# A change to a kernel

A Trainium2 kernel in Tile. Each change is traced through the code before it is run; then its result is given, and at the end why.

## The inputs

From the reference program:

~~~python
D_MODEL = 1024
BATCH = 1
SEQ = 512
DEPTH = 4
N_MIXERS = 3
GRID_W = 64
EPS = 1e-6
CONV_WIDTH = 31
NAT_HEADS = 16
NAT_HEAD_DIM = D_MODEL // NAT_HEADS
NAT_MAX_KH = 8
NAT_KW = 16
RET_HEADS = 4
RET_KEY_DIM = D_MODEL // RET_HEADS
RET_VAL_DIM = 2 * RET_KEY_DIM
RET_CHUNK = 128
RET_ROPE_BASE = 10000.0
FFN_DIM = ((8 * D_MODEL // 3 + 127) // 128) * 128
FFN_CONV_WIDTH = 3
N_CONV_LAYERS = (DEPTH + 2) // 3
N_NAT_LAYERS = (DEPTH + 1) // 3
N_RET_LAYERS = DEPTH // 3
kernel_name = 'hybrid_conv_nat_retention_encoder'
_drawn_inputs = setup_inputs
def setup_inputs(seed: int = 0) -> dict:
    key = jax.random.key(seed)
    ks = iter(jax.random.split(key, 32))
    f32 = jnp.float32
    D = D_MODEL
    def nrm(shape, scale):
        return jax.random.normal(next(ks), shape, f32) * scale
    def gain(shape):
        return 1.0 + nrm(shape, 0.02)
    ret_in = 2 * RET_HEADS * RET_KEY_DIM + 2 * RET_HEADS * RET_VAL_DIM
    hv = RET_HEADS * RET_VAL_DIM
    decay_base = 5.0 + jnp.arange(RET_HEADS, dtype=f32)
    return {
        'x': nrm((BATCH, SEQ, D), 1.0),
        'norm1_g': gain((DEPTH, D)),
        'norm2_g': gain((DEPTH, D)),
        'conv_w_in': nrm((N_CONV_LAYERS, D, 2 * D), D ** -0.5),
        'conv_b_in': nrm((N_CONV_LAYERS, 2 * D), 0.02),
        'conv_dw_w': nrm((N_CONV_LAYERS, CONV_WIDTH, D), CONV_WIDTH ** -0.5),
        'conv_dw_b': nrm((N_CONV_LAYERS, D), 0.02),
        'conv_ln_g': gain((N_CONV_LAYERS, D)),
        'conv_ln_b': nrm((N_CONV_LAYERS, D), 0.02),
        'conv_w_out': nrm((N_CONV_LAYERS, D, D), D ** -0.5),
        'nat_w_qkv': nrm((N_NAT_LAYERS, D, 3 * D), D ** -0.5),
        'nat_q_norm_g': gain((N_NAT_LAYERS, NAT_HEAD_DIM)),
        'nat_k_norm_g': gain((N_NAT_LAYERS, NAT_HEAD_DIM)),
        'nat_rpb': nrm((N_NAT_LAYERS, NAT_HEADS, 2 * NAT_MAX_KH - 1, 2 * NAT_KW - 1), 0.02),
        'nat_w_out': nrm((N_NAT_LAYERS, D, D), D ** -0.5),
        'ret_w_in': nrm((N_RET_LAYERS, D, ret_in), D ** -0.5),
        'ret_log2_inv_decay': decay_base[None, None, :] + nrm((N_RET_LAYERS, 2, RET_HEADS), 0.1),
        'ret_gn_g': gain((N_RET_LAYERS, hv)),
        'ret_w_out': nrm((N_RET_LAYERS, hv, D), hv ** -0.5),
        'ffn_w_up': nrm((DEPTH, D, 2 * FFN_DIM), D ** -0.5),
        'ffn_dw_w': nrm((DEPTH, FFN_CONV_WIDTH, 2 * FFN_DIM), FFN_CONV_WIDTH ** -0.5),
        'ffn_dw_b': nrm((DEPTH, 2 * FFN_DIM), 0.02),
        'ffn_w_down': nrm((DEPTH, FFN_DIM, D), FFN_DIM ** -0.5),
    }
def setup_inputs(seed=0):
    import zlib
    import numpy as np
    out = dict(_drawn_inputs(seed))
    spreads = {}
    factors = {'nat_q_norm_g': 8.0, 'nat_k_norm_g': 8.0, 'nat_rpb': 8.0, 'ret_gn_g': 6.624}
    for name, (base, spread) in spreads.items():
        noise = np.random.default_rng([zlib.crc32(name.encode()), seed]).standard_normal(out[name].shape)
        drawn = base * np.exp(spread * noise) if base else spread * noise
        out[name] = __import__('jax').numpy.asarray(drawn.astype(out[name].dtype))
    for name, factor in factors.items():
        out[name] = (out[name] * factor).astype(out[name].dtype)
    return out
~~~

## The kernel

This version passes the check below. Parts that the changes do not touch are left out, as marked.

~~~python
from contextlib import ExitStack, contextmanager
import concourse.bass as bass
import concourse.tile as tile
from concourse import mybir
from concourse.masks import make_identity
from concourse._compat import with_exitstack
F32 = mybir.dt.float32
F32R = mybir.dt.float32r
I32 = mybir.dt.int32
AF = mybir.ActivationFunctionType
ALU = mybir.AluOpType
AX = mybir.AxisListType
MUL, ADD, SUB = ALU.mult, ALU.add, ALU.subtract
PSUM = bass.MemoryType.PSUM
P = 128
T = 512
D = 1024
KD = D // P
DEPTH = 4
EPS = 1e-6
CW = 31
FT = 22
FC = 3
NH = 16
HD = 64
RH = 4
DTAB = 896
COLS = {}
_n = 0
for _name, _w in (
    ("n1g", 32), ("n2g", 32), ("cbin", 32), ("clg", 16), ("clb", 16), ("qg", 1), ("kg", 1), ("gng", 16), ("logd", 8),
    ("fdw", 4 * 44 * FC), ("fdb", 4 * 44), ("cwd", 2 * CW), ("cbd", 2),
):
    COLS[_name] = _n
    _n += _w
NPAR = _n
STAGES = None
PRE = True
HV = {0: (0, 256), 2: (256, 512), 4: (512, 1024)}
PF = (0,)
S2 = (2, 4, 2, 2)
GS = 2
NQK = 1
RW = "tile"
SH = 4
PH = 8
NQ = T // PH
QL = NQ + 4
SLOTS = ((1, 0, 0, 8), (0, 128, 0, 7), (4, 240, 1, 7), (2, 352, 0, 8), (3, 480, 0, 8))
GW = 608
NPS = (3, 5)
NTMP = 3
NE = 3
NO = 6
NBM = 2
NORM = "D"
NORDER = "p0 a0 p1 a1 p2 w0 a2 p3 a3 w12 w3".split()
NRAW = 2
HPO = 100000
NQZ = 2
BNG = ((0, 16, 16), (16, 28, 24), (28, 30, 30), (30, 31, 31), (31, 32, 32))
NWARM = 13
CD = 6
CORDER = (CD, 0, 1, 2, 3, 4, 5, 7)
CTAPS = (0, 3, 5, 5, 5, 5, 5, 3, 0, 0)
PARTS = ((0, 4), (4, 8))
PART_COL = (0, 2048)
REST = 16
SLOT_H = 4
NT_FFN = 7
NWS = 3
SCALED = (5, 7, 5, 5)
UPS = ((10, 12, 18, 19), (11, 13, 18, 19), (10, 12, 18, 19), (10, 12, 18, 19))
COMBO = (4, 5, 6, 7)
ACC = tuple(n for n in range(3, 2 * FT, 2) if n // 2 not in (8, 9, 16, 17))
@with_exitstack
def tile_trunk(
    ctx: ExitStack,
    tc: tile.TileContext,
    xT, par, cos, sin, nmask, rel,
    cw_in, cdw, cdb, cw_out, nat_qkv, rpb, nat_out,
    ret_qk, ret_v, ret_g, ret_out, f_up, f_us, f_down, f_rest,
    out,
):
    nc = tc.nc
    const = ctx.enter_context(tc.tile_pool(name="const", bufs=1))
    wraw = ctx.enter_context(tc.tile_pool(name="wraw", bufs=NRAW))
    whi = ctx.enter_context(tc.tile_pool(name="whi", bufs=3))
    wlo = ctx.enter_context(tc.tile_pool(name="wlo", bufs=3))
    small = ctx.enter_context(tc.tile_pool(name="small", bufs=6))
    uid = [0]
    def nm(s):
        uid[0] += 1
        return f"{s}{uid[0]}"
    cur = {}
    def stage_pools(st, tmps, na, nb):
        cur["t"] = st.enter_context(tc.tile_pool(name=nm("tmp"), bufs=tmps, reuse_waits=RW))
        cur["a"] = st.enter_context(tc.tile_pool(name=nm("psa"), bufs=na, space=PSUM, reuse_waits=RW))
        cur["b"] = cur["a"] if nb == 0 else st.enter_context(
            tc.tile_pool(name=nm("psb"), bufs=nb, space=PSUM, reuse_waits=RW))
    psa, psb = "a", "b"
    def bank(which):
        return cur[which].tile([P, T], F32, tag="ps", name=nm("ps"))
    def t512(dt=F32):
        return cur["t"].tile([P, T], dt, tag="t", name=nm("t"))
    def sm(w, dt=F32):
        if w <= 4:
            return small.tile([P, 4], dt, tag="s4", name=nm("sm"), bufs=24)[:, :w]
        if w <= 8:
            return small.tile([P, 8], dt, tag="s8", name=nm("sm"), bufs=8)[:, :w]
        return small.tile([P, 16], dt, tag="s16", name=nm("sm"), bufs=16)[:, :w]
    ident = const.tile([P, P], F32, tag="ident", name="ident")
    make_identity(nc, ident)
    zero = const.tile([P, 1], F32, tag="zero", name="zero")
    nc.vector.memset(zero, 0.0)
    epst = const.tile([P, 1], F32, tag="eps", name="epst")
    nc.vector.memset(epst, EPS)
    x = [const.tile([P, T], F32, tag=f"x{k}", name=f"x{k}") for k in range(KD)]
    xhi = [const.tile([P, T], F32R, tag=f"xh{k}", name=f"xh{k}") for k in range(KD)]
    xlo = [const.tile([P, T], F32R, tag=f"xl{k}", name=f"xl{k}") for k in range(KD)]
    pt = const.tile([P, NPAR], F32, tag="par", name="par")
    png = const.tile([P, 64], F32, tag="png", name="png")
    nc.scalar.dma_start(png, par[:, :64])
    def pc(name, i=0, w=1):
        c = COLS[name] + i
        if c < 64:
            return png[:, c:c + w]
        return pt[:, c:c + w]
    rstd_bc = const.tile([P, T], F32, tag="rbc", name="rstd_bc")
    sqacc = const.tile([P, T], F32, tag="sqacc", name="sqacc")
    rstd_col = const.tile([P, 4], F32, tag="rcol", name="rstd_col")
    def hp():
        return tc.high_priority(None if HPO < 0 else HPO) if HPO else ExitStack()
    def load_raw(src, n):
        raw = wraw.tile([P, D], F32, tag="wr", name=nm("wr"))
        state["load"] = nc.sync.dma_start(raw[:, :n], src)
        return raw
    def load_w(src, n, eng=nc.vector):
        return split_w(load_raw(src, n), n, eng)
    def split_w(raw, n, eng):
        hi = whi.tile([P, D], F32R, tag="wh", name=nm("wh"))
        lo = wlo.tile([P, D], F32R, tag="wl", name=nm("wl"))
        nc.scalar.copy(hi[:, :n], raw[:, :n])
        eng.tensor_tensor(lo[:, :n], raw[:, :n], hi[:, :n].bitcast(F32), SUB)
        return hi, lo
    def load_w_acc(src, n):
        raw = load_raw(src, n)
        hi = whi.tile([P, D], F32R, tag="wh", name=nm("wh"))
        lo = wlo.tile([P, D], F32R, tag="wl", name=nm("wl"))
        nc.scalar.copy(hi[:, :n], raw[:, :n])
        nc.scalar.activation(lo[:, :n], raw[:, :n], AF.Copy, scale=-1.0)
        nc.gpsimd.dma_start(lo[:, :n], src.bitcast(F32R), accum_op=ADD)
        return hi, lo
    def mm3(o, wh, wl, ah, al, first, last, free=False):
        nc.tensor.matmul(o, wh, ah, start=first, stop=False, skip_group_check=free)
        nc.tensor.matmul(o, wh, al, start=False, stop=False, skip_group_check=free)
        nc.tensor.matmul(o, wl, ah, start=False, stop=last, skip_group_check=free)
    def mm3s(o, wh, wl, ah, al, first, last):
        nc.tensor.matmul(o, ah, wh, start=first, stop=False)
        nc.tensor.matmul(o, ah, wl, start=False, stop=False)
        nc.tensor.matmul(o, al, wh, start=False, stop=last)
    def split(src, hi, lo, n=None):
        state["cast"] = nc.scalar.copy(hi, src)
        return nc.vector.tensor_tensor(lo, src, hi.bitcast(F32), SUB)
# ... lines 165 to 177 left out
    def rsqrt_act(var, w):
        v, q, y, a, r = sm(w), sm(w), sm(w), sm(w), sm(w)
        nc.vector.tensor_scalar(v, var, EPS, None, ADD)
        nc.scalar.activation(q, var, AF.Sqrt, bias=epst)
        state["sqrt"] = nc.scalar.activation(sm(1), q[:, :1], AF.Silu)
        nc.vector.reciprocal(y, q)
        nc.vector.scalar_tensor_tensor(a, y, -0.5, y, MUL, MUL)
        nc.vector.tensor_tensor(a, a, v, MUL)
        nc.vector.scalar_tensor_tensor(r, a, 1.5, y, ADD, MUL)
        return r
    def colsum(acc, ps):
        for b in range(4):
            nc.tensor.transpose(ps[:, b * P:(b + 1) * P], acc[:, b * P:(b + 1) * P], ident)
        c = sm(4)
        nc.vector.tensor_reduce(c, ps.rearrange("p (b f) -> p b f", b=4), AX.X, ADD)
        return c
    def bcast(col, ps):
        for b in range(4):
            nc.tensor.transpose(
                ps[:, b * P:(b + 1) * P], col[:, b:b + 1].broadcast_to([P, P]), ident)
    state = {"late": [], "squares": []}
    dram = ctx.enter_context(tc.tile_pool(name="dram", bufs=1, space=bass.MemoryType.DRAM))
    xd = [dram.tile([P, T], F32, tag=f"xd{k}", name=f"xd{k}") for k in range(KD)]
    @contextmanager
    def behind(*names):
        with ExitStack() as st:
            for n in names:
                st.enter_context(tc.issue_after(state[n].ins))
            yield
    def prep(k, gname, gi, perm=False, square=True, late=0):
        g = pc(gname, gi + k)
        src = x[k]
# ... lines 210 to 215 left out
        def low():
            nc.vector.scalar_tensor_tensor(ol, src, g, oh.bitcast(F32), MUL, SUB)
# ... lines 218 to 221 left out
        if late == 2:
            state["squares"].append(lambda: squares(k, src, perm, wait=True))
        elif square:
            squares(k, src, perm)
    def squares(k, src, perm=False, eng=None, wait=False):
        eng = eng or state.get("sq", nc.gpsimd)
        sq = t512() if k else sqacc
        nc.scalar.activation(sq.rearrange("p (c r) -> p r c", r=8) if perm else sq, src, AF.Square)
        if k == 0 and wait:
            state["wait"] = nc.gpsimd.tensor_copy(sm(1), xlo[KD - 1][:, :1].bitcast(F32))
        if k:
            with tc.issue_after(state["wait"].ins) if wait else ExitStack():
                eng.tensor_tensor(sqacc, sq, sqacc, ADD)
    def stats1(ps=None):
        ps = bank(psb) if ps is None else ps
        c = colsum(sqacc, ps)
        v = sm(4)
        nc.vector.tensor_scalar(v, c, 1.0 / D, EPS, MUL, ADD)
        r = rsqrt(v, 4)
        nc.vector.tensor_copy(rstd_col, r)
    def stats2(phased=None):
        ps = bank(psb)
        bcast(rstd_col, ps)
        nc.scalar.copy(rstd_bc, ps)
        if phased is not None:
            nc.scalar.copy(phased, ps.rearrange("p (q s) -> p s q", s=PH))
    def residual(k, ps, perm=False):
        if perm:
            state["res"] = nc.vector.tensor_tensor(
                x[k].rearrange("p (r c) -> p r c", r=8),
                ps.rearrange("p (c r) -> p r c", r=8),
                x[k].rearrange("p (r c) -> p r c", r=8), ADD)
        else:
            nc.vector.tensor_tensor(x[k], ps, x[k], ADD)
    def ffn(l, after):
        with ExitStack() as st:
            stage_pools(st, NT_FFN, 8, 0)
            hp = st.enter_context(tc.tile_pool(name=nm("ffn"), bufs=1, reuse_waits=RW))
            def up(n):
                c = n // 2 + FT * (n % 2)
                ps = bank(psa)
                acc = n in ACC
                wh, wl = load_w_acc(f_up[l, c], D) if acc else load_w(f_up[l, c], D)
                for k in range(KD):
                    s = slice(k * P, (k + 1) * P)
                    if acc:
                        nc.tensor.matmul(ps, wh[:, s], xhi[k], start=k == 0, stop=False)
                        nc.tensor.matmul(ps, wh[:, s], xlo[k], start=False, stop=False)
                    else:
                        mm3(ps, wh[:, s], wl[:, s], xhi[k], xlo[k], k == 0, k == KD - 1)
                for k in range(KD if acc else 0):
                    nc.tensor.matmul(ps, wl[:, k * P:(k + 1) * P], xhi[k], start=False, stop=k == KD - 1)
                if n == 3 and l == 1:
                    stats1(state["spare"])
                if n == S2[l]:
                    stats2()
                    scale_first()
                if n == SCALED[l] - 1:
                    scale_rest()
                return ps
            def scale_first():
                for k in range(KD):
                    nc.vector.scalar_tensor_tensor(
                        x[k], x[k], pc("n2g", l * 8 + k), rstd_bc, MUL, MUL)
            def scale_rest():
                for k in range(KD):
                    split(x[k], xhi[k], xlo[k])
            ch, cl = {}, {}
            def combos(p):
                e, o = x[2 * p], x[2 * p + 1]
                c = hp.tile([P, D], F32, tag="ws", name=nm("cx"), bufs=NWS)
                q = [c[:, i * 256:(i + 1) * 256] for i in range(4)]
                nc.vector.tensor_tensor(q[0], e[:, 256:], e[:, :256], SUB)
                nc.vector.tensor_tensor(q[1], o[:, :256], e[:, :256], SUB)
                nc.vector.scalar_tensor_tensor(q[2], o[:, :256], -1.0, q[0], MUL, SUB)
                nc.vector.scalar_tensor_tensor(q[3], q[2], -1.0, o[:, 256:], MUL, SUB)
                cl[p] = hp.tile([P, D], F32R, tag=f"cl{p}", name=nm("cl"))
                for k, h in ((2 * p, slice(0, T)), (2 * p + 1, slice(T, D))):
                    ch[k] = const.tile([P, T], F32R, tag=f"x{k}", name=nm("ch"))
                    split(c[:, h], ch[k], cl[p][:, h])
            def xblock(p, b):
                if b in (1, 2, 3):
                    k, c = 2 * p + (b > 1), slice(256 * (b % 2), 256 * (b % 2) + 256)
                    return xhi[k][:, c], xlo[k][:, c]
                i = {4: 0, 5: 1, 0: 2, 6: 3}[b]
                return (ch[2 * p + i // 2][:, i % 2 * 256:i % 2 * 256 + 256],
                        cl[p][:, i * 256:(i + 1) * 256])
            open_macro, ahead = [], {}
            def uprod(o, w, b, start, stop=True):
                for p in range(4):
                    s = slice(p * P, (p + 1) * P)
                    mm3(o, w[0][:, s], w[1][:, s], *xblock(p, b),
                        start and p == 0, stop and p == 3, True)
            def finish_up():
                if open_macro:
                    w, v, s12 = open_macro.pop()
                    uprod(v[:, :256], w["sg"], 2, False)
                    uprod(v[:, 256:], w["a12"], 3, True)
                    nc.vector.tensor_tensor(s12, v, s12, ADD)
            def up_macro(j):
                w = weights(*ahead.pop(j))
                xb, v = bank(psa), bank(psa)
                xc = xb[:, :256]
                s12, u2 = t512(), t512()
                uprod(xc, w["a11"], 1, True)
                nc.scalar.copy(s12[:, 256:], xc)
                uprod(v[:, 256:], w["a22"], 6, True)
                uprod(xc, w["s2"], 0, False)
                nc.scalar.copy(s12[:, :256], xc)
                uprod(v[:, :256], w["s1"], 4, True)
                uprod(xc, w["s3"], 5, False)
                finish_up()
# ... lines 334 to 339 left out
            def mid(j, pv, pg):
# ... lines 341 to 357 left out
                if j >= REST:
                    nc.vector.tensor_tensor(acc[0], acc[0], acc[1], MUL)
                    r = j - REST
                    if r % 3 == 0:
                        for h in "hl":
                            t = hp.tile([P, 7, 256], F32R, tag=f"H{h}{r // 3}", name=nm("H" + h))
# ... lines 364 to 368 left out
                if j % 2 == 0:
                    cur_f["F"] = hp.tile([P, 7, 256], F32, tag="F", name=nm("F"))
                F, b = cur_f["F"], 2 * (j % 2)
                nc.vector.tensor_tensor(F[:, b:b + 2, :].rearrange("p a b -> p (a b)"), acc[0], acc[1], MUL)
                if j % 2 == 0:
                    return
                nc.vector.tensor_tensor(
                    F[:, 4:6, :], F[:, 1:3, :], F[:, :1, :].broadcast_to([P, 2, 256]), SUB)
                nc.vector.scalar_tensor_tensor(F[:, 0, :], F[:, 2, :], -1.0, F[:, 4, :], MUL, SUB)
                nc.vector.scalar_tensor_tensor(F[:, 6, :], F[:, 0, :], -1.0, F[:, 3, :], MUL, SUB)
                hi = hp.tile([P, 7, 256], F32R, tag=f"Hh{p % SLOT_H}", name=nm("Hh"))
                lo = hp.tile([P, 7, 256], F32R, tag=f"Hl{p % SLOT_H}", name=nm("Hl"))
                split(F, hi, lo)
                H[p] = (hi, lo)
            def up_first():
                spare = bank(psa)
                pss, ws = [], []
                for n in range(2):
                    pss.append(bank(psa))
                    raw = load_raw(f_up[l, n * FT], D)
                    with behind("att") if l == 1 else ExitStack():
                        ws.append(split_w(raw, D, nc.gpsimd if n in PF and l != 1 else nc.vector))
                with tc.issue_after(state["res"].ins) if l == 1 else ExitStack():
                    while state["late"]:
                        state["late"].pop(0)()
                    while state["squares"]:
                        state["squares"].pop(0)()
                for k in range(KD):
                    s = slice(k * P, (k + 1) * P)
                    for ps, (wh, wl) in zip(pss, ws):
                        nc.tensor.matmul(ps, wh[:, s], xhi[k], start=k == 0, stop=False)
                        nc.tensor.matmul(ps, wl[:, s], xhi[k], start=False, stop=False)
                for k in range(KD):
                    s = slice(k * P, (k + 1) * P)
                    for ps, (wh, wl) in zip(pss, ws):
                        nc.tensor.matmul(ps, wh[:, s], xlo[k], start=False, stop=k == KD - 1)
                if l != 1:
                    stats1(spare)
                else:
                    state["spare"] = spare
                return pss
            def sums(src, gate=None):
                n = src.shape[-1] // 4
                r13 = hp.tile([P, D], F32, tag="ws", name=nm("ws"), bufs=NWS)
                sg = hp.tile([P, D], F32, tag="wq", name=nm("wq"))
                with tc.issue_after(gate.ins) if gate else ExitStack():
                    nc.sync.dma_start(
                        r13[:, :2 * n].rearrange("p (b n) -> p b n", b=2),
                        src[:, 2 * n:3 * n].unsqueeze(1).broadcast_to([P, 2, n]))
                    nc.gpsimd.dma_start(r13[:, :2 * n], src[:, :2 * n], accum_op=ADD)
                    nc.sync.dma_start(sg[:, n:2 * n], src[:, 3 * n:])
                return src, r13, sg
            def weights(src, r13, sg):
                n = src.shape[-1] // 4
                r1 = load_raw(src[:, :2 * n], 2 * n)
                w1 = split_w(r1, 2 * n, nc.vector)
                w13 = split_w(r13, 2 * n, nc.vector)
                r2 = r13[:, n:2 * n]
                nc.vector.tensor_tensor(r2, r2, r1[:, :n], ADD)
                h2 = hp.tile([P, T], F32R, tag="h2", name=nm("h2"))
                l2 = hp.tile([P, T], F32R, tag="l2", name=nm("l2"))
                split(r2, h2[:, :n], l2[:, :n])
                nc.vector.tensor_tensor(sg[:, :n], r2, sg[:, n:2 * n], ADD)
                h4 = hp.tile([P, D], F32R, tag="h4", name=nm("h4"))
                l4 = hp.tile([P, D], F32R, tag="l4", name=nm("l4"))
                split(sg[:, :2 * n], h4[:, :2 * n], l4[:, :2 * n])
                u = lambda w, b: (w[0][:, b * n:(b + 1) * n], w[1][:, b * n:(b + 1) * n])
                return {"a11": u(w1, 0), "a22": u(w1, 1), "s3": u(w13, 0), "s1": u(w13, 1),
                        "s2": u((h2, l2), 0), "sg": u((h4, l4), 0), "a12": u((h4, l4), 1)}
            def down_w(i, q, gate=None):
                p0, p1 = PARTS[q]
                c = PART_COL[q]
                return weights(*sums(f_down[l, i][:, c:c + 4 * (p1 - p0) * P], gate))
            def prod(o, w, q, b, start, stop=True, part=None):
                p0, p1 = PARTS[q]
                for p in part or range(p0, p1):
                    s = slice((p - p0) * P, (p - p0 + 1) * P)
                    hi, lo = H[p]
                    mm3(o, w[0][:, s], w[1][:, s], hi[:, b, :], lo[:, b, :],
                        start and p == p0, stop and p == p1 - 1, True)
            def down(q, first, late, filler):
                p0, p1 = PARTS[q]
                def finish(i, w, v, s12):
                    prod(v[:, :256], w["sg"], q, 2, False)
                    prod(v[:, 256:], w["a12"], q, 3, True)
                    nc.vector.tensor_tensor(s12, v, s12, ADD)
                    nc.gpsimd.dma_start(xd[2 * i + 1], s12, accum_op=ADD)
                prev = None
                for i in range(4):
                    w = down_w(i, q) if i else first
                    xb, v = bank(psa), bank(psa)
                    xc = xb[:, :256]
                    s12 = t512()
                    if i == 0:
                        prod(xc, w["a11"], q, 1, True, part=range(p0, p1 - 1))
                        prod(v[:, 256:], w["a22"], q, 6, True, part=range(p0, p1 - 1))
                    now = range(p1 - 1, p1) if i == 0 else None
                    prod(xc, w["a11"], q, 1, True, part=now)
                    nc.scalar.copy(s12[:, 256:], xc)
                    prod(v[:, 256:], w["a22"], q, 6, True, part=now)
                    prod(xc, w["s2"], q, 0, False)
                    nc.scalar.copy(s12[:, :256], xc)
                    prod(v[:, :256], w["s1"], q, 4, True)
                    prod(xc, w["s3"], q, 5, False)
                    u2 = t512()
                    nc.scalar.activation(u2.rearrange("p (h t) -> p h t", h=2),
                                         xc.unsqueeze(1).broadcast_to([P, 2, 256]), AF.Copy, scale=-1.0)
                    nc.vector.tensor_tensor(u2, u2, v, SUB)
                    nc.gpsimd.dma_start(xd[2 * i], u2, accum_op=ADD)
                    if prev:
                        finish(*prev)
                    prev = (i, w, v, s12)
                late()
                filler()
                finish(*prev)
            def down_rest():
                kn = FT - REST
                def term(ps, w, k, c=slice(0, T)):
                    s = slice(k * P, (k + 1) * P)
                    h, m = rest[REST + k]
                    mm3(ps[:, c], w[0][:, s], w[1][:, s], h[:, c], m[:, c], k == 0, k == kn - 1)
                load = lambda o: load_w(f_rest[l, o], kn * P)
                first = [(bank(psa), load(o)) for o in range(3)]
                for ps, w in first:
                    for k in range(kn - 1):
                        term(ps, w, k)
                for o in range(KD):
                    if o >= KD - 1 - (l == 1):
                        w = load(o)
                        for c in (slice(0, 256), slice(256, 512)):
                            ps = bank(psa)
                            for k in range(kn):
                                term(ps, w, k, c)
                            nc.vector.tensor_tensor(x[o][:, c], ps[:, c], x[o][:, c], ADD)
                            if l == DEPTH - 1:
                                store(o, c)
                        if l < DEPTH - 1:
                            after(o)
                        continue
                    if o < len(first):
                        ps, w = first[o]
                        term(ps, w, kn - 1)
                    else:
                        ps, w = bank(psa), load(o)
                        for k in range(kn):
                            term(ps, w, k)
                    residual(o, ps)
                    after(o)
            ups = up_first()
            for k in range(KD):
                nc.sync.dma_start(xd[k], x[k])
            done, n = 0, 2
            def mids(upto):
                nonlocal done
                while done < upto:
                    for _ in mid(done, ups[2 * done], ups[2 * done + 1]):
                        pass
                    done += 1
            def fetch_sums(j):
                if j in UPS[l] and j not in ahead:
                    ahead[j] = sums(f_us[l, UPS[l].index(j)], state["load"])
            def ups_of(j):
                nonlocal n
                fetch_sums(j + 1)
                if j in UPS[l] and n < 2 * j + 2:
                    ups.extend(up_macro(j))
                    n += 2
                while n < 2 * j + 2:
                    ups.append(up(n))
                    finish_up()
                    n += 1
                if j in COMBO:
                    combos(COMBO.index(j))
            starts = {2 * p1 + (l == 1 and q == 0): q for q, (_, p1) in enumerate(PARTS)}
            for j in range(1, FT):
                ups_of(j)
                w0 = down_w(0, starts[j], state["load"]) if j in starts else None
                if n > S2[l]:
                    mids(j)
                if w0:
                    down(starts[j], w0, lambda: mids(j + 1), lambda: ups_of(j + 1))
            mids(FT)
            for k in range(KD):
                x[k] = const.tile([P, T], F32, tag=f"x{k}", name=nm("x"))
                nc.gpsimd.dma_start(x[k], xd[k])
            state["sq"] = nc.vector
            down_rest()
            del state["sq"]
    def conv(j, after):
        with ExitStack() as st:
            stage_pools(st, 8, 4, 4)
            cp = st.enter_context(tc.tile_pool(name=nm("cv"), bufs=1, reuse_waits=RW))
            y = cp.tile([P, SH, D], F32, tag="y", name=nm("y"))
            bias = cp.tile([P, D], F32, tag="bias", name=nm("bias"))
            early = kind == "conv" and j == 0 and bool(first)
            if not early:
                nc.scalar.dma_start(bias, cdb[j])
            bst = cp.tile([P, SH, len(BNG), 6], F32, tag="bst", name=nm("bst"))
            rph = cp.tile([P, PH, NQ], F32, tag="rph", name=nm("rph"))
            with ExitStack() as s2:
                up = s2.enter_context(tc.tile_pool(name=nm("cvu"), bufs=1, reuse_waits=RW))
                dp = s2.enter_context(tc.tile_pool(name=nm("cvd"), bufs=2, reuse_waits=RW))
                us = [up.tile([P, PH, QL], F32, tag=f"u{i}", name=nm("u")) for i in range(2)]
                ud = up.tile([P, T + CW - 1], F32, tag="ud", name=nm("ud"))
                yd = up.tile([P, T], F32, tag="yd", name=nm("yd"))
                nc.vector.memset(ud[:, :CW // 2], 0.0)
                nc.vector.memset(ud[:, T + CW // 2:], 0.0)
                for u in us:
                    nc.vector.memset(u[:, :, :2], 0.0)
                    nc.vector.memset(u[:, :, QL - 2:], 0.0)
                def after_squares(ap):
                    nc.vector.tensor_copy(ap, sqacc[:, :1])
                def front(m):
                    where = psb if early and m == CD else psa
                    pa, pg = bank(where), bank(where)
                    ws = state.pop("first", None) if m == CD else None
                    if ws:
                        for k in range(KD):
                            s = slice(k * P, (k + 1) * P)
                            for ps, (wh, wl) in zip((pa, pg), ws):
                                mm3(ps, wh[:, s], wl[:, s], xhi[k], xlo[k], k == 0, k == KD - 1)
                        after_squares(bias[:, :1])
                        nc.scalar.dma_start(bias, cdb[j])
                        stats1()
                        stats2(rph)
                    else:
                        for (ps, c) in ((pg, m + 8), (pa, m)):
                            wh, wl = load_w(cw_in[j, c], D)
                            for k in range(KD):
                                s = slice(k * P, (k + 1) * P)
                                mm3(ps, wh[:, s], wl[:, s], xhi[k], xlo[k], k == 0, k == KD - 1)
                            if m == CD:
                                stats2(rph) if c == m else stats1()
                    ta, tg = t512(), t512()
                    rb = rstd_bc
                    if m != CD:
                        ta, tg = (t.rearrange("p (s q) -> p s q", s=PH) for t in (ta, tg))
                        pa, pg = (t.rearrange("p (q s) -> p s q", s=PH) for t in (pa, pg))
                        rb = rph
                    nc.vector.tensor_tensor(tg, pg, rb, MUL)
                    nc.scalar.activation(tg, tg, AF.Sigmoid, bias=pc("cbin", j * 16 + 8 + m))
                    nc.vector.tensor_tensor(ta, pa, rb, MUL)
                    if m == CD:
                        nc.vector.scalar_tensor_tensor(
                            ud[:, CW // 2:CW // 2 + T], ta, pc("cbin", j * 16 + m), tg, ADD, MUL)
# ... lines 614 to 617 left out
                    xf = dp.tile([P, PH, QL], F32, tag="xf", name=nm("xf"))
                    for b in range(PH):
                        nc.gpsimd.dma_start(xf[:, b, :], u[16 * b:16 * b + 16])
                    X = dp.tile([P, PH, 2, QL], F32R, tag="X", name=nm("X"), bufs=3)
# ... lines 622 to 632 left out
                            def half(ap, h, order):
                                return ap.rearrange(order + " -> p h q r", h=2, r=SH)[:, h]
# ... lines 635 to 644 left out
                def taps(m, X, half):
                    last = m == 7 and half == 1
                    pss = [bank(psb) for _ in range(2 if last else 1)]
                    for i in range(2):
                        ps = pss[-1] if i else pss[0]
                        b = half * 2 + i
                        raw = dp.tile([P, 2 * GW], F32, tag="wraw", name=nm("wraw"), bufs=5)
                        if early and m * 4 + b < 5:
                            after_squares(raw[:, :1])
                        nc.sync.dma_start(raw, cdw[j, m * 4 + b])
                        W = dp.tile([P, 2, 2 * GW], F32R, tag="W", name=nm("W"), bufs=3)
                        with tc.issue_after(state["u"].ins) if early and m * 4 + b < 5 else ExitStack():
                            split(raw, W[:, 0], W[:, 1])
                        for g in range(2):
                            xg = X[:, b * 2 + g]
                            for a, w0, r0, nr in SLOTS:
                                o = ps[:NQ, (i * 2 + g) * P + r0 * 16:(i * 2 + g) * P + (r0 + nr) * 16]
                                w = slice(g * GW + w0, g * GW + w0 + nr * 16)
                                q = slice(a, a + NQ)
                                nc.tensor.matmul(o, xg[:, 0, q], W[:, 0, w], start=a == 1, stop=False)
# ... lines 665 to 683 left out
                    if last:
                        wp = bank(psa)
                        with tc.issue_after(mm.ins):
                            for _ in range(NWARM):
                                nc.tensor.matmul(wp, xhi[0][:, :P], xhi[0], start=True, stop=True)
                        with tc.issue_after(state["cast"].ins):
                            nc.scalar.activation(sm(1), zero, AF.Sqrt)
# ... lines 691 to 704 left out
            sp = st.enter_context(tc.tile_pool(name=nm("cvs"), bufs=1, reuse_waits=RW))
            sh = [sp.tile([P, T], F32R, tag=f"sh{k}", name=nm("sh")) for k in range(8)]
            sl = [sp.tile([P, T], F32R, tag=f"sl{k}", name=nm("sl")) for k in range(8)]
            def norm(k):
# ... lines 709 to 711 left out
                t = sp.tile([P, T], F32, tag="yn", name=nm("yn"), bufs=4)
# ... lines 713 to 724 left out
            def out_mm(ps, w, k, c=slice(0, T)):
                s = slice(k * P, (k + 1) * P)
                mm3(ps[:, c], w[0][:, s], w[1][:, s], sh[k][:, c], sl[k][:, c],
                    k == 0 and c.start == 0, k == 7)
            def finish(o, ps):
                xv = x[o].rearrange("p (q h r) -> p q h r", h=2, r=SH)
                nc.vector.tensor_tensor(xv, ps.rearrange("p (r h q) -> p q h r", r=SH, h=2), xv, ADD)
                after(o)
            w0, w1 = load_w(cw_out[j, 0], D), load_w(cw_out[j, 1], D)
            p0, p1 = bank(psa), bank(psa)
            norm(0)
            for k in range(8):
                if k < 7:
                    norm(k + 1)
                for c in (slice(0, 256), slice(256, 512)) if k == 0 else (slice(0, T),):
                    out_mm(p0, w0, k, c)
                    out_mm(p1, w1, k, c)
            finish(0, p0)
            finish(1, p1)
            for o in range(2, 8):
                ps = bank(psa)
                if o in (3, 4):
                    w = tuple(sp.tile([P, D], F32R, tag=f"w{o}{i}", name=nm("wx")) for i in range(2))
# ... lines 748 to 754 left out
    def nat(after):
        PER = 4
        with ExitStack() as st:
            stage_pools(st, NTMP, *NPS)
            np1 = st.enter_context(tc.tile_pool(name=nm("nat"), bufs=1, reuse_waits=RW))
            np2 = st.enter_context(tc.tile_pool(name=nm("nat2"), bufs=2, reuse_waits=RW))
            mask = np1.tile([P, 3, 256], F32, tag="mask", name=nm("mask"))
            nc.scalar.dma_start(mask, nmask.rearrange("p (v k) -> p v k", v=3))
            kstart = (0, 64, 192, 256)
            qzs = [[np1.tile([P, 2, T], F32R, tag=f"qz{n}{i}", name=nm("qz")) for i in range(2)]
                   for n in range(NQZ)]
            zz = np1.tile([P, 1], F32, tag="zz", name=nm("zz"))
# ... lines 767 to 771 left out
            def part_proj(g, part):
                pss = [bank(psa), bank(psa)]
                ws = [load_w(nat_qkv[part, g, kc], D) for kc in range(2)]
                for tb in range(4):
                    for k in range(KD):
# ... lines 777 to 779 left out
                        mm3s(pss[tb // 2][:, (tb % 2) * 256:(tb % 2) * 256 + 256],
                             wh[:, s], wl[:, s], xhi[k][:, q], xlo[k][:, q],
                             k == 0, k == KD - 1)
                    if g == 0 and part == 0 and tb == 1:
                        stats1()
                return [pss[tb // 2][:, (tb % 2) * 256:(tb % 2) * 256 + 256] for tb in range(4)]
            def proj(g):
                qk = np2.tile([P, 2, 4, 256], F32, tag="qk", name=nm("qk"), bufs=NQK)
                for part in range(2):
                    pss = part_proj(g, part)
                    with hp():
                        ss = np2.tile([P, 16], F32, tag="ss", name=nm("ss"))
# ... lines 792 to 814 left out
                va = np2.tile([P, 4, 2, 256], F32R, tag="va", name=nm("va"))
                vs = np2.tile([P, 3, 2, 256], F32R, tag="vs", name=nm("vs"))
# ... lines 817 to 827 left out
            def att_prep(g, pi, qk):
                qz = qzs[(2 * g + pi) % NQZ]
                kh = np2.tile([P, T], F32R, tag="kh", name=nm("kh"))
                kl = np2.tile([P, T], F32R, tag="kl", name=nm("kl"))
# ... lines 832 to 847 left out
            def att_pair(g, pi, qz, kh, kl, va, vs):
                hi = np1.tile([P, T], F32R, tag="oh", name=nm("oh"), bufs=NO)
                lo = np1.tile([P, T], F32R, tag="ol", name=nm("ol"), bufs=NO)
                bms = []
                for i2 in range(2):
                    W = np2.tile([P, 384], F32, tag="W", name=nm("W"))
                    nc.sync.dma_start(W, wd[g * PER + pi * 2 + i2])
                    bm = np1.tile([P, 3, 256], F32, tag="bm", name=nm("bm"), bufs=NBM)
# ... lines 856 to 866 left out
            def att_step(g, pi, i2, pr, qz, kh, kl, bm, va, vs):
                hh = pi * 2 + i2
                S = bank(psb)
                for i in range(2):
# ... lines 871 to 873 left out
                    mm3(S[:, i * 256:(i + 1) * 256], qz[i2][:, 0, qs], qz[i2][:, 1, qs],
                        kh[:, ks], kl[:, ks], True, True)
                e = np1.tile([P, T], F32, tag="e", name=nm("e"), bufs=NE)
                mn, sx, rx = sm(2), sm(2), sm(2)
# ... lines 878 to 886 left out
                for i in range(2):
                    ei = e[:, i * 256:(i + 1) * 256]
                    if g == 3 and i == 1:
                        nc.scalar.activation(ei, ei, AF.Copy, scale=rx[:, i:i + 1])
                    else:
# ... lines 892 to 894 left out
                ph = np2.tile([P, T], F32R, tag="ph", name=nm("ph"))
                pl = np2.tile([P, T], F32R, tag="pl", name=nm("pl"))
# ... lines 897 to 907 left out
            def att(g, qk, va, vs):
                if PRE:
                    pre = [att_prep(g, pi, qk) for pi in range(2)]
                    return [att_pair(g, pi, *pre[pi], va, vs) for pi in range(2)]
                return [att_pair(g, pi, *att_prep(g, pi, qk), va, vs) for pi in range(2)]
            def wout(gs, ohl):
                n = 2 * len(gs)
                for o4 in range(2):
                    ws = [load_w(nat_out[g, o4], D) for g in gs]
                    for oi in range(4):
                        o = o4 * 4 + oi
                        ps = bank(psa)
                        for k in range(n):
                            wh, wl = ws[k // 2]
                            s = slice((oi * 2 + k % 2) * P, (oi * 2 + k % 2 + 1) * P)
                            mm3(ps, wh[:, s], wl[:, s], ohl[k][0], ohl[k][1], k == 0, k == n - 1)
                        residual(o, ps, perm=True)
                        if gs[-1] == 3:
                            after(o)
# ... lines 927 to 936 left out
    def log_gamma(rp):
        def sm(w, dt=F32):
            return rp.tile([P, 8], dt, tag="lgt", name=nm("lgt"), bufs=8)
# ... lines 940 to 983 left out
    def ret(after):
        with ExitStack() as st:
            stage_pools(st, 9, 4, 4)
            rp = st.enter_context(tc.tile_pool(name=nm("ret"), bufs=1, reuse_waits=RW))
            for n in ("z", "s", "s2", "ser", "w", "m", "ln"):
                lg[n] = rp.tile([P, 8], F32, tag="lg" + n, name=nm("lg"))
            lgam = log_gamma(rp)
            cs = rp.tile([P, T], F32, tag="cs", name=nm("cs"))
            sn = rp.tile([P, T], F32, tag="sn", name=nm("sn"))
            nc.scalar.dma_start(cs, cos)
            nc.scalar.dma_start(sn, sin)
            rl = rp.tile([P, DTAB], F32, tag="rel", name=nm("rel"))
            nc.scalar.dma_start(rl, rel)
            def table(h):
                tb = rp.tile([P, DTAB], F32, tag="dt", name=nm("dt"))
                t2 = rp.tile([P, DTAB], F32, tag="dt2", name=nm("dt2"))
                nc.vector.tensor_scalar(tb, rl, 0.0, lgam[:, h:h + 1], ALU.max, MUL)
                nc.vector.tensor_scalar(t2, rl, 0.0, lgam[:, 4 + h:5 + h], ALU.min, MUL)
                nc.vector.tensor_tensor(tb, tb, t2, SUB)
                nc.scalar.activation(tb, tb, AF.Exp)
                return tb
            def qkproj(h):
                res = []
                for part in range(2):
                    pp = []
                    for i in range(2):
# ... lines 1010 to 1014 left out
                        pp.append(ps)
                        if h == 0 and part == 0:
                            stats1() if i == 0 else stats2()
                    if h == 0 and part == 0:
                        nc.vector.tensor_tensor(cs, cs, rstd_bc, MUL)
                        nc.vector.tensor_tensor(sn, sn, rstd_bc, MUL)
# ... lines 1021 to 1027 left out
                    for i in range(2):
                        hi = rp.tile([P, T], F32R, tag=f"qk{part}{i}h", name=nm("qkh"))
                        lo = rp.tile([P, T], F32R, tag=f"qk{part}{i}l", name=nm("qkl"))
# ... lines 1031 to 1033 left out
            def vproj(h):
# ... lines 1035 to 1045 left out
                for tb in range(4):
                    hi = rp.tile([P, T], F32R, tag=f"v{tb}h", name=nm("vh"))
                    lo = rp.tile([P, T], F32R, tag=f"v{tb}l", name=nm("vl"))
# ... lines 1049 to 1053 left out
            def scores(h, qk, tb):
                aa = []
                for a in range(4):
# ... lines 1057 to 1065 left out
                    hi = rp.tile([P, T], F32R, tag=f"a{a}h", name=nm("ah"))
                    lo = rp.tile([P, T], F32R, tag=f"a{a}l", name=nm("al"))
# ... lines 1068 to 1070 left out
            def gproj(h, i0, i1):
                gs = []
                for i in range(i0, i1):
# ... lines 1074 to 1080 left out
                    gt = rp.tile([P, T], F32, tag=f"g{i}", name=nm("g"))
# ... lines 1082 to 1084 left out
            def av(h, aa, vv):
                oo = []
                for ib in range(4):
# ... lines 1088 to 1092 left out
                    bs = small.tile([P, 6], F32, tag="bs", name=nm("bs"))
                    nc.vector.bn_stats(bs, ps)
                    mv = small.tile([P, 2], F32, tag="mv", name=nm("mv"))
# ... lines 1096 to 1099 left out
                    o = rp.tile([P, T], F32, tag=f"o{ib}", name=nm("o"))
# ... lines 1101 to 1103 left out
            def gate(h, oo, gs, e0, e1):
                yy = []
                for e in range(e0, e1):
# ... lines 1107 to 1113 left out
                    hi = rp.tile([P, T], F32R, tag=tag + "h", name=nm("yh"))
                    lo = rp.tile([P, T], F32R, tag=tag + "l", name=nm("yl"))
# ... lines 1116 to 1118 left out
            def wout(h, yy):
                for o2 in range(4):
                    wh, wl = load_w(ret_out[h, o2], D)
                    for oi in range(2):
                        ps = bank(psa)
                        for e in range(4):
                            s = slice((oi * 4 + e) * P, (oi * 4 + e + 1) * P)
                            mm3(ps, wh[:, s], wl[:, s], yy[e][0], yy[e][1], e == 0, e == 3)
                        residual(o2 * 2 + oi, ps)
            def part(ps, w, yy, oi, first, last):
                for e in range(4):
                    s = slice((oi * 4 + e) * P, (oi * 4 + e + 1) * P)
                    mm3(ps, w[0][:, s], w[1][:, s], yy[e][0], yy[e][1],
                        first and e == 0, last and e == 3)
            def pair_wout(pss, h, o2, yy):
                w = load_w(ret_out[h, o2], D)
                for oi in range(2):
                    part(pss[oi], w, yy, oi, h == 2, h == 3)
                    if h == 3:
                        residual(o2 * 2 + oi, pss[oi])
                        after(o2 * 2 + oi)
            qk, vv = qkproj(0), vproj(0)
            for h in range(RH):
# ... lines 1142 to 1145 left out
                if h < 3:
                    qk = qkproj(h + 1)
                    yy = gate(h, oo, gs, 0, 4)
                    vv = vproj(h + 1)
                    if h < 2:
# ... lines 1151 to 1153 left out
                else:
                    gs += gproj(h, 3, 4)
                    y3 = gate(h, oo, gs, 0, 4)
                    early = []
                    for o2 in range(2):
# ... lines 1159 to 1166 left out
    def nat_bias():
        gp = dram.tile([NH, 8, 504], F32, tag="gp", name="gp")
        wd = dram.tile([NH, P, 384], F32, tag="wd", name="wd")
        with tc.tile_pool(name="zp", bufs=1) as zp:
            z = zp.tile([P, 504], F32, tag="z", name="z")
# ... lines 1172 to 1185 left out
    def prep_for(i):
        kind, l = seq[i]
        return lambda k: prep(k, "n2g" if kind == "ffn" else "n1g", l * 8, kind == "nat", late=(1 + (l == 1)) * (kind == "ffn"))
    def store(k, c=slice(0, T)):
        nc.sync.dma_start(out[k * P:(k + 1) * P, c], x[k][:, c])
    def load_x(k):
        nc.sync.dma_start(x[k], xT[k * P:(k + 1) * P, :])
    kind, l = seq[0]
    first = []
    if kind == "conv":
        for c in (CD, CD + 8):
            first.append((wraw.tile([P, D], F32, tag="wr", name=nm("wr")),
                          whi.tile([P, D], F32R, tag="wh", name=nm("wh")),
                          wlo.tile([P, D], F32R, tag="wl", name=nm("wl")),
                          cw_in[l // 3, c]))
    halves = HV
    for k in range(KD):
        if k in halves:
            a, b = halves[k]
            load_x(k)
            for i, (raw, hi, lo, src) in enumerate(first):
                (nc.scalar if i and k < 4 else nc.sync).dma_start(raw[:, a:b], src[:, a:b])
        else:
            load_x(k)
    nc.sync.dma_start(pt[:, 64:], par[:, 64:])
    with ExitStack() as st:
# ... lines 1212 to 1214 left out
        for _ in range(10):
            nc.tensor.matmul(wp, wz[:, :P], wz, start=True, stop=True)
        for k in range(KD):
            for i in range(2):
                if k in halves and first:
                    a, b = halves[k]
                    raw, hi, lo, src = first[i]
                    split(raw[:, a:b], hi[:, a:b], lo[:, a:b])
                if i == 0:
                    prep(k, "n2g" if kind == "ffn" else "n1g", l * 8, kind == "nat", square=False)
        with tc.issue_after(state["hi"].ins):
            for k in range(KD):
                squares(k, x[k], kind == "nat", nc.vector)
    if first:
        state["first"] = [f[1:3] for f in first]
    wd = None
    for i, (kind, l) in enumerate(seq):
        if wd is None and (i > 0 or kind == "nat"):
            wd = nat_bias()
        after = prep_for(i + 1) if i + 1 < len(seq) else store
# ... lines 1235 to 1242 left out
def _layout(inp):
    import numpy as np
    f = {k: np.asarray(v) for k, v in inp.items()}
    def tiles(w):
        *lead, a, b = w.shape
        w = w.reshape(*lead, a // P, P, b // P, P)
        n = len(lead)
        w = w.transpose(*range(n), n + 2, n + 1, n, n + 3)
        return w.reshape(*lead, b // P, P, a)
    def cols(v):
        *lead, a = v.shape
        return np.moveaxis(v.reshape(-1, P), 1, 0)
    par = np.zeros((P, NPAR), np.float32)
    def put(name, v):
        par[:, COLS[name]:COLS[name] + v.shape[1]] = v
# ... lines 1258 to 1304 left out
    fus = np.stack([np.stack([np.concatenate(
        [fu[l, :, par, :, j + c].transpose(1, 0, 2).reshape(P, T)
         for c, par in ((0, 0), (FT, 1), (FT, 0), (0, 1))], -1) for j in UPS[l]]) for l in range(DEPTH)])
    fd = f["ffn_w_down"].reshape(4, FT, P, 8, P)
    macros = []
    for i in range(4):
        units = [fd[:, 2 * p0 + par:2 * p1:2, :, o] for p0, p1 in PARTS
                 for o, par in ((2 * i + 1, 0), (2 * i, 1), (2 * i, 0), (2 * i + 1, 1))]
        macros.append(np.concatenate(
# ... lines 1314 to 1316 left out
    arrays = {
# ... lines 1318 to 1335 left out
        "f_us": fus,
        "f_down": fdown,
        "f_rest": frest,
    }
    return {k: np.ascontiguousarray(v) for k, v in arrays.items()}
def kernel(**inputs):
# ... lines 1342 to 1346 left out
    args = [
        nc.dram_tensor(f"in_{n}", a.shape, mybir.dt.from_np(a.dtype), kind="ExternalInput").ap()
        for n, a in arrays.items()
    ]
    args.append(nc.dram_tensor("out_0", (D, T), F32, kind="ExternalOutput").ap())
    with tile.TileContext(nc, schedule_with_timeline_sim=True) as tc:
        tile_trunk(tc, *args)
    r = run_bass_kernel_spmd(nc, [{f"in_{n}": a for n, a in arrays.items()}], core_ids=[0])
    return np.ascontiguousarray(r.results[0]["out_0"].T)[None]
~~~

## The check

Each version is built for the chip and then run in the instruction-level simulator with its race detector on. The run must end, and the outputs must be finite and agree with the reference within bounds. A version can fail by a data race, a semaphore race, a deadlock, NaN or inf, wrong values, a read of memory that it has not written, or a refusal by the build. The simulator fills memory that was never written with NaN and refuses most reads of bytes that still belong to an earlier tile. Tile gives a tile its slot at its first write; tiles of one tag take their slots in the order in which the code first writes them, while other ready work may be reordered; a deadlock over slots is found when the kernel is built. The race detector takes semaphore waits and drains, with what follows from them, as order. Queue order serves between TensorE's matmuls and transposes, except in the row-tile case below; on another engine it does not order a compute instruction's write after an earlier compute instruction's read, whatever the distance. It also counts as data races, when nothing orders them, two engines on one PSUM bank and 32-partition quadrant, reads included; two matmuls from different row tiles of one tiling mode into one bank and quadrant; and two Pool instructions in which different Q7 cores both read or both write the same 16 partitions, the cores being counted from each operand's start partition. A wait on an engine's compute instruction covers its earlier compute instructions. Most reads of SBUF or PSUM bytes last written under another tensor's name are refused, padding included.

## Change 1, to the kernel above

~~~diff
--- before.py
+++ after.py
@@ -70,7 +70,7 @@
 NT_FFN = 7
 NWS = 3
 SCALED = (5, 7, 5, 5)
-UPS = ((10, 12, 18, 19), (11, 13, 18, 19), (10, 12, 18, 19), (10, 12, 18, 19))
+UPS = ((10, 11, 17, 18, 19), (11, 12, 17, 18, 19), (10, 11, 17, 18, 19), (10, 11, 17, 18, 19))
 COMBO = (4, 5, 6, 7)
 ACC = tuple(n for n in range(3, 2 * FT, 2) if n // 2 not in (8, 9, 16, 17))
 @with_exitstack
~~~

### Trace

1. The diff has one hunk, the constant `UPS`. Layers 0, 2 and 3 go from macros at j = 10, 12, 18, 19 to 10, 11, 17, 18, 19; layer 1 goes from 11, 13, 18, 19 to 11, 12, 17, 18, 19. It touches the shape of `fus`/`f_us` (5 macros per layer), the index `UPS[l].index(j)`, the time of every `sums` fetch (tags `ws` and `wq`), the tags of `weights` (`wr`, `wh`, `wl`, `h2`, `l2`, `h4`, `l4`), and the PSUM banks of `up_macro`.

2. Does the host array still match? `fus` stacks `for j in UPS[l]` for each layer, and all four tuples have five members, so `np.stack` gets equal shapes. `f_us[l, UPS[l].index(j)]` runs 0 to 4 against a leading size of 5. The argument's shape is taken from the array. The indexing closes.

3. Do the operands exist for the new macros? `combos` runs at j = 4 to 7, before j = 10, and `xblock` reads `ch` and `cl` thereafter. `ups_of(17)` appends one pair and does `n += 2`, from 34 to 36, the same count as two `up` calls. Some lines of `up_macro` are left out, but its signature and return are used as before. `ACC` members 22/23 and 34/35 that are now macros are simply never passed to `up`. No fault here.

4. SBUF space: no new tag and no larger tile, so the pools keep their size.

5. Slots of the prefetch. `sums` writes `r13` (tag `ws`, `bufs=NWS` = 3) and `sg = hp.tile([P, D], F32, tag="wq", ...)`, which has no `bufs`, so it takes the pool's `bufs=1`. The only printed writer of `wq` is `sums`, reached from `fetch_sums` and from `down_w`. Each `sg` is finished in `weights`: `nc.vector.tensor_tensor(sg[:, :n], r2, sg[:, n:2 * n], ADD)`, then `split(sg[:, :2 * n], h4..., l4...)`. `h4` and `l4` also have one slot each.

6. First trips in layer 0. `ups_of(8)` fetches nothing, as 9 is not in `UPS`. `starts` is {8: 0, 16: 1}; `down(0, ...)` calls `down_w` for i = 1, 2, 3, then the filler `ups_of(9)` fetches macro 10, after all `sg` of the down pass. At j = 10, `fetch_sums(11)` precedes `up_macro(10)`. Is that a cycle on `wq`? `sg(11)` waits for `sg(10)`, whose readers in `weights` need `sg(10)`, `r13(10)`, a raw load, `h4(10)` and `l4(10)`, and `wh` and `wl` slots for the splits before them. None depends on `sg(11)`, and other ready work may pass the blocked DMA. The adjacent pair closes.

7. Trip j = 16. `ups_of(16)` begins with `fetch_sums(17)`. 17 is now in `UPS[0]` and not in `ahead`, so `sg(17)` is written to the single `wq` slot. `ups_of(16)` then emits up(32) and up(33), and does not consume macro 17. Next comes `w0 = down_w(0, starts[j], state["load"])`, with `starts[16]` = 1: it calls `sums` and needs `wq` for `sg(d0)`. That slot frees only when the readers of `sg(17)` have run.

8. Where are those readers? `ahead.pop(17)` is in `up_macro(17)`, called from the filler `ups_of(17)` inside `down`, after i = 0 to 3. Could the scheduler move them forward? The last reader is the split of `sg(17)`, which first writes `h4(17)` and `l4(17)`. The code writes `h4(d0)`, `h4(d1)`, `h4(d2)`, `h4(d3)` before `h4(17)`, and tiles of one tag are first written in code order. So `h4(17)` waits for `h4(d0)`. `h4(d0)` is the hi part of `sg(d0)`, so it waits for the first write of `sg(d0)`, which waits for the `wq` slot held by `sg(17)`, which waits for the split into `h4(17)`. The cycle is closed and involves no timing.

9. Does `ws` with three slots avoid it? `r13(17)` and `r13(d0)` fit together, but `r13` is not in the cycle. The gate on `state["load"]` only adds an issue edge behind an earlier load and opens nothing.

10. Was this edge absent before? With 18 as the next macro, `fetch_sums(18)` ran in the filler `ups_of(17)`, after the four `down_w` calls. Layer 1 has `starts` {9: 0, 16: 1}; its q = 0 pass fetches 11 in the filler `ups_of(10)`, which is sound, while its j = 16 trip repeats step 7.

11. PSUM in the filler: `up_macro(17)` takes two more banks from a pool of eight while the down pass still holds `v` for `finish(3)`. Left-out lines of `mid` prevent a full release count, but step 8 is met earlier.

12. Weighing: indices, shapes and space close. The cycle of `wq` against `h4` at j = 16 of the first FFN layer is certain on every schedule and is a slot deadlock, found when the kernel is built. The forecast is a deadlock.

Verdict before the run: it deadlocks (chance of passing: 3 in 100).

### Result

The version deadlocked.

~~~text
DeadlockException: Deadlock detected!
Tile wq588_4491 (needed by I-4494, InstDMACopy from kernel.py::419) is waiting for a slot of tag 'wq' of pool 'ffn289' (bufs=1); all of that tag's slots are held by wq578_4424.
Tile ws621_4721 (needed by I-4723, InstDMACopy from kernel.py::415) is waiting for a slot of tag 'ws' of pool 'ffn289' (bufs=3); all of that tag's slots are held by ws577_4423, ws587_4490, ws606_4601.
Tile wr657_4980 (needed by I-4981, InstDMACopy from kernel.py::136) is waiting for a slot of tag 'wr' of pool 'wraw' (bufs=2); all of that tag's slots are held by wr623_4726, wr638_4846.
Tile x726_5538 (needed by I-5539, InstDMACopy from kernel.py::553) is waiting for a slot of tag 'x0' of pool 'const' (bufs=1); all of that tag's slots are held by ch359_2932.
Tile x728_5542 (needed by I-5543, InstDMACopy from kernel.py::553) is waiting for a slot of tag 'x2' of pool 'const' (bufs=1); all of that tag's slots are held by ch375_3024.
If the tiles on a line above must be live at the same time, raise bufs= for their tag or give some of them another tag.
  line 1352, in kernel: with tile.TileContext(nc, schedule_with_timeline_sim=True) as tc:
~~~

## Trying a fix

Step 8 found this fault. The message's first line is its `wq` edge: `wq588_4491` waits for the slot (bufs=1) held by `wq578_4424`, the early `sg` of macro 17. The `ws`, `wr` and `x` lines are likely the queue behind it. The repair must fetch 17 only after all four `down_w` calls.

~~~diff
--- before.py
+++ after.py
@@ -530,5 +530,8 @@
             def ups_of(j):
                 nonlocal n
-                fetch_sums(j + 1)
+                if j - 1 in starts and n < 2 * j + 2:
+                    fetch_sums(j)
+                if j not in starts:
+                    fetch_sums(j + 1)
                 if j in UPS[l] and n < 2 * j + 2:
                     ups.extend(up_macro(j))
~~~

At j = 16 the fetch is held back; the filler `ups_of(17)` fetches 17, then 18, behind the down pass, and the `n` guard stops a second fetch of 17. `h4(17)` waits for `finish(d3)`, which needs nothing of macro 17. New risks are a macro inside the filler, with its `t` and PSUM slots beside the open down product, and the error of the extra macro in each layer. A pass is likelier than not. Chance of passing: 77 in 100.

The patched version passed the check.

The run confirms that the cycle is gone, that the filler `ups_of(17)` can hold a macro, and that values stay within bounds; the patched version was not run on a chip. The patch cures the fault and keeps every index of `UPS`. It gives up fetching macro 17 ahead of the down pass. "The repair must fetch 17" late is too strong: it is one cure, and the message names others, more slots or another tag; a second slot was not tried.

## Why change 1 failed

The deciding rule is that tiles of one tag are first written in code order, so a one-slot prefetch whose last reader first writes a tile of another tag is freed only once that reader has its own slot in that order. It comes from the check's first-write rule and the code's slot counts. Before the change, 17 was in no tuple of `UPS`, so `fetch_sums(17)` at j = 16 did nothing: no prefetched `sg` was still waiting for its readers when the second down pass called `sums`.

On a chip. The build stops while the instructions are being ordered, so no program exists and nothing reaches a chip.

On a chip. The build stops while the instructions are being ordered, so no program exists and nothing reaches a chip.

The trace in hindsight. Steps 7 and 8 decided it, and they hold.

Step 3 is false in "`ACC` members 22/23 and 34/35": `ACC` holds only odd n and excludes n // 2 = 17, so only 23 of those is a member. Step 5 is false in "The only printed writer of `wq` is `sums`": `weights` also writes `sg[:, :n]`; `sums` is the only first writer.

The patched version keeps 10, 11 and 11, 12, and its pass agrees with step 6 that adjacent macros close. It also settles the bank question of step 11, which touched left-out lines of `mid`: a macro inside the down pass builds and runs. The pass likewise bears out step 3 where it touched left-out lines of `up_macro`.

To carry over. When a change moves a prefetch ahead of other users of a tag and the prefetched tiles can hold all of that tag's slots, check that no reader which must free them writes a tile of a tag that a blocked user must write first in code order. More slots for that second tag do not change the order of its first writes.
